# A change to a kernel

A Trainium2 kernel in Tile. Each change is traced through the code before it is run; then its result is given, and at the end why.

## The inputs

From the reference program:

~~~python
D_MODEL = 1024
BATCH = 1
SEQ = 1024
DEPTH = 1
DEC_BATCH = 1
DEC_SEQ = 64
PAST_LEN = 512
CHUNK = 64
LEFT_CHUNKS = 8
BAND = 512
N_HEADS_SB = 8
N_HEADS_CB = 8
HEAD_DIM = 64
WIDTH_SB = 512
WIDTH_CB = 512
REL_CLIP = 128
Q_BLOCK = 128
EPS = 1e-6
NEG_INF = -1e30
ATTN_SCALE = 0.125
IN_COLS = 6144
SPLIT_POINTS = (512, 1024, 1536, 2048, 2560, 3072, 3584, 4096, 5120)
kernel_name = "hybrid_stickbreak_chunkband_stream_step"
_drawn_inputs = setup_inputs
def setup_inputs(seed: int = 0) -> dict:
    key = jax.random.key(seed)
    ks = jax.random.split(key, 14)
    f = jnp.float32
    r = min(BAND, PAST_LEN)
    def nrm(k, shape, scale):
        return jax.random.normal(k, shape, f) * scale
    return {
        "x_prompt": nrm(ks[0], (BATCH, SEQ, D_MODEL), 1.0),
        "x_sample": nrm(ks[1], (DEC_BATCH, DEC_SEQ, D_MODEL), 1.0),
        "cache_sb_k": nrm(ks[2], (DEPTH, DEC_BATCH, PAST_LEN, N_HEADS_SB, HEAD_DIM), 1.0),
        "cache_sb_v": nrm(ks[3], (DEPTH, DEC_BATCH, PAST_LEN, N_HEADS_SB, HEAD_DIM), 1.0),
        "cache_cb_k": nrm(ks[4], (DEPTH, DEC_BATCH, r, N_HEADS_CB, HEAD_DIM), 1.0),
        "cache_cb_v": nrm(ks[5], (DEPTH, DEC_BATCH, r, N_HEADS_CB, HEAD_DIM), 1.0),
        "norm_w": 1.0 + nrm(ks[6], (DEPTH, D_MODEL), 0.05),
        "w_in": nrm(ks[7], (DEPTH, D_MODEL, IN_COLS), D_MODEL ** -0.5),
        "q_norm_w": 1.0 + nrm(ks[8], (DEPTH, HEAD_DIM), 0.05),
        "k_norm_w": 1.0 + nrm(ks[9], (DEPTH, HEAD_DIM), 0.05),
        "rel_bias": nrm(ks[10], (DEPTH, N_HEADS_CB, 2 * REL_CLIP + 1), 0.5),
        "w_proj_sb": nrm(ks[11], (DEPTH, WIDTH_SB, D_MODEL), WIDTH_SB ** -0.5),
        "w_proj_cb": nrm(ks[12], (DEPTH, WIDTH_CB, D_MODEL), WIDTH_CB ** -0.5),
        "w_out": nrm(ks[13], (DEPTH, D_MODEL, D_MODEL), D_MODEL ** -0.5),
    }
def setup_inputs(seed=0):
    import zlib
    import numpy as np
    out = dict(_drawn_inputs(seed))
    spreads = {}
    factors = {'cache_sb_k': 4.589, 'cache_cb_k': 3.275, 'q_norm_w': 8.0, 'rel_bias': 4.11}
    for name, (base, spread) in spreads.items():
        noise = np.random.default_rng([zlib.crc32(name.encode()), seed]).standard_normal(out[name].shape)
        drawn = base * np.exp(spread * noise) if base else spread * noise
        out[name] = jnp.asarray(drawn.astype(out[name].dtype))
    for name, factor in factors.items():
        out[name] = (out[name] * factor).astype(out[name].dtype)
    return out
~~~

## The kernel

This version passes the check below. Parts that the changes do not touch are left out, as marked.

~~~python
from contextlib import ExitStack
import concourse.bass as bass
import concourse.tile as tile
from concourse import mybir
from concourse._compat import with_exitstack
from concourse.masks import make_identity
F32 = mybir.dt.float32
F32R = mybir.dt.float32r
AF = mybir.ActivationFunctionType
OP = mybir.AluOpType
AX = mybir.AxisListType
PS = bass.MemoryType.PSUM
DR = bass.MemoryType.DRAM
D = 1024
KT = 8
NP = 1024
NS = 64
T = NP + NS
NT = 9
PAST = 512
NPAIR = 4
EPS = 1e-6
BIG = 1e30
CH = [(0, 384), (384, 768), (768, 1088)]
HF = T // 2
XC = [(0, 256), (256, HF)]
@with_exitstack
def hybrid_step_kernel(ctx: ExitStack, tc: tile.TileContext, x_prompt, x_sample, c_sbk, c_sbv, c_cbk, c_cbv,
# ... lines 29 to 31 left out
    V, A, G, TE, SP = nc.vector, nc.scalar, nc.gpsimd, nc.tensor, nc.sync
# ... lines 33 to 36 left out
    c_sbk, c_sbv, c_cbk, c_cbv = (a[0, 0].rearrange("t h d -> t (h d)") for a in (c_sbk, c_sbv, c_cbk, c_cbv))
# ... lines 38 to 41 left out
    def rdma(out, in_):
        out, in_ = (a if isinstance(a, bass.AP) else a[:] for a in (out, in_))
        SP.dma_start(out.bitcast(F32), in_.bitcast(F32))
    def rows(t):
        return 128 if t < 8 else NS
    def tok(prompt, sample, t):
        return prompt[t * 128:(t + 1) * 128] if t < 8 else sample[:, :]
    def xc(t):
        return t * 128 if t < 4 else HF + (t - 4) * 128
    def pieces(a, b):
        out = []
        for c0, c1, n0 in ((0, 512, 0), (512, HF, NP), (HF, HF + 512, 512), (HF + 512, T, NP + 32)):
            x, y = max(a, c0), min(b, c1)
            if x < y:
                out.append((x - a, n0 + x - c0, y - x))
        return out
    dram = ctx.enter_context(tc.tile_pool(name="dram", bufs=1, space=DR))
    d_sbv = dram.tile([T, 512], F32, name="d_sbv")
    d_cbv = dram.tile([T, 512], F32, name="d_cbv")
    d_qT = {b: [dram.tile([128, 2, T], F32R, name=f"d_q{b}T{p}") for p in range(NPAIR)] for b in ("sb", "cb")}
    d_kT = {b: [dram.tile([128, 2, T], F32R, name=f"d_k{b}T{p}") for p in range(NPAIR)] for b in ("sb", "cb")}
    d_cT = {b: [dram.tile([128, 2, PAST], F32R, name=f"d_c{b}T{p}") for p in range(NPAIR)] for b in ("sb", "cb")}
    d_z = {b: [dram.tile([128, T], F32, name=f"d_z{b}{p}") for p in range(NPAIR)] for b in ("sb", "cb")}
    d_g = {b: [dram.tile([128, T], F32, name=f"d_g{b}{u}") for u in range(KT)] for b in ("sb", "cb")}
    d_o = {b: [dram.tile([128, T], F32, name=f"d_o{b}{p}") for p in range(NPAIR)] for b in ("sb", "cb")}
    d_rb = [dram.tile([128, 768], F32, name=f"d_rb{h}") for h in range(8)]
    consts = ctx.enter_context(tc.tile_pool(name="consts", bufs=1))
    def pad(pool, n):
        pool.tile([128, n // 4], F32, name=f"pad{n}", bufs=1)
    pad(consts, 96)
    ident = consts.tile([128, 128], F32, name="ident")
    make_identity(nc, ident)
    pad(consts, 64)
    wpool = ctx.enter_context(tc.tile_pool(name="wp", bufs=2))
    class Weights:
        def __init__(self):
            self.src, self.raw, self.sp = {}, {}, {}
        def load(self, key, pool, src, shape, extra="", nx=1):
            raw = pool.tile(shape, F32, name="wraw" + extra, bufs=nx if extra else 2)
            SP.dma_start(raw, src)
            self.raw[key] = (raw, pool, shape, extra)
        def hi(self, key):
            raw, pool, shape, extra = self.raw[key]
            h = pool.tile(shape, F32R, name="whi" + extra, bufs=2)
            A.activation(h, raw, AF.Copy)
            self.sp[key] = (h, None)
        def lo(self, key, eng=None):
            raw, pool, shape, extra = self.raw.pop(key)
            h = self.sp[key][0]
            l = pool.tile(shape, F32R, name="wlo" + extra, bufs=2)
            (eng or G).tensor_tensor(out=l, in0=raw, in1=h[:].bitcast(F32), op=OP.subtract)
            self.sp[key] = (h, l)
        def split(self, key, eng=None):
            self.hi(key)
            self.lo(key, eng)
    W = Weights()
    def load_unit(j):
        c = units[j][1]
        W.load(("u", j), wpool, w_in[:, c:c + 128].rearrange("(k p) n -> p k n", p=128), [128, KT, 128])
    xpool = ctx.enter_context(tc.tile_pool(name="xn", bufs=1, side="right"))
    x0 = xpool.tile([128, 4, T], F32R, name="xa")
    xm = xpool.tile([128, 2, 4, T], F32R, name="xm")
    x3 = xpool.tile([128, 4, T], F32R, name="xb")
    xhl = [[x0[:], xm[:, 0]], [xm[:, 1], x3[:]]]
    def xk(s, k):
        return xhl[s][k // 4][:, k % 4]
# ... lines 108 to 113 left out
    units = [("ev_act", 5120 + 128 * j, (AF.Copy, d_g["cb"][j])) for j in range(KT)]
    def put_t(dst, src):
        A.activation(dst[0], src, AF.Copy)
        V.tensor_tensor(out=dst[1], in0=src, in1=dst[0].bitcast(F32), op=OP.subtract)
    def make_t(tm, pool):
        x = lambda s, h, k, c: xhl[s][h][:, k, c * HF:(c + 1) * HF].bitcast(F32)
        def put(n, k, src):
            put_t([tm[n][s][:, k] for s in range(2)], src)
        def sub(a, b, k):
            d = pool.tile([128, HF], F32, name="d")
            V.tensor_tensor(out=d, in0=x(0, *a[:1], k, a[1]), in1=x(0, *b[:1], k, b[1]), op=OP.subtract)
            V.tensor_tensor(out=d, in0=d, in1=x(1, *a[:1], k, a[1]), op=OP.add)
            V.tensor_tensor(out=d, in0=d, in1=x(1, *b[:1], k, b[1]), op=OP.subtract)
            return d
        def less(h, c, d, k):
            e = pool.tile([128, HF], F32, name="d")
            V.tensor_tensor(out=e, in0=x(0, h, k, c), in1=d, op=OP.subtract)
            V.tensor_tensor(out=e, in0=e, in1=x(1, h, k, c), op=OP.add)
            return e
        def sums_of(k):
            d = sub((0, 1), (0, 0), k)
            yield 0, k, d
            d = less(1, 1, d, k)
            yield 1, k, d
            yield 3, k, less(1, 0, d, k)
            yield 2, k, sub((1, 1), (0, 1), k)
        held = None
# ... lines 141 to 147 left out
    psF = ctx.enter_context(tc.tile_pool(name="af", bufs=2, space=PS))
    with ExitStack() as ph:
        sx = ExitStack()
        natx = sx.enter_context(tc.tile_pool(name="natx", bufs=2))
        pn = ph.enter_context(tc.tile_pool(name="pn", bufs=2, side="right"))
        p1x = ExitStack()
        p1 = p1x.enter_context(tc.tile_pool(name="p1", bufs=2))
        psA = ph.enter_context(tc.tile_pool(name="p1acc", bufs=1, space=PS))
        psT = ph.enter_context(tc.tile_pool(name="p1tr", bufs=2, space=PS))
        psK = ph.enter_context(tc.tile_pool(name="p1k", bufs=1, space=PS))
        TO = [8] + list(range(8))
        NB = [1024, 2560, 2816, 2048, 2304, 1280, 3072, 3328]
        nb = len(NB)
        xts, xns, hl, cks = {}, {}, {}, {}
        def load_x(t):
            xt = p1.tile([128, D], F32, name="xt", bufs=4)
            SP.dma_start(xt[:rows(t)], tok(x_prompt, x_sample, t))
            xts[t] = xt
        def load_nat(i, h):
            W.load((i, h), wpool if h == 0 else natx,
                   w_in[h * 512:(h + 1) * 512, NB[i]:NB[i] + 256].rearrange("(k p) n -> p k n", p=128),
                   [128, 4, 256], "" if h == 0 else "x")
        load_x(8)
        nw = p1.tile([128, D], F32, name="nw", bufs=1)
# ... lines 172 to 177 left out
        half = pn.tile([128, 8], F32, name="half", bufs=1)
        G.memset(half, -0.5)
        wqk = pn.tile([128, 2, 64], F32, name="wqk", bufs=1)
        rbs = {}
        def load_rb():
            rbs[0] = p1.tile([128, 8, 257], F32, name="ck", bufs=1)
            SP.dma_start(rbs[0], rel_bias[0:1].to_broadcast([128, 8, 257]))
        def make_rb(h):
            rb = rbs[0]
            rx = p1.tile([128, 768], F32, name="rx", bufs=3)
            V.tensor_scalar(rx[:, 0:512], rb[:, h, 256:257].to_broadcast([128, 512]), -1.0, None, op0=OP.mult)
            V.tensor_scalar(rx[:, 512:768], rb[:, h, 255::-1], -1.0, None, op0=OP.mult)
            SP.dma_start(d_rb[h], rx)
        def rsqrt(dst, src, scale, n):
            G.tensor_scalar(dst, src, scale, EPS, op0=OP.mult, op1=OP.add)
            G.tensor_tensor(out=dst, in0=dst, in1=half[:src.shape[0], :n], op=OP.pow)
        rst = {}
        def prep_s(t):
            r = rows(t)
            sq = p1.tile([128, D], F32, name="sq", bufs=1)
            ms = p1.tile([128, 1], F32, name="ms", bufs=4)
            rst[t] = p1.tile([128, 1], F32, name="rs", bufs=4)
            A.activation(sq[:r], xts[t][:r], AF.Square, accum_out=ms[:r])
            rsqrt(rst[t][:r], ms[:r], 1.0 / D, 1)
        def prep_a(t):
            r = rows(t)
            xt = xts.pop(t)
            xn = p1.tile([128, D], F32, name="xn", bufs=2)
            for c in (slice(0, 512), slice(512, D)):
                V.scalar_tensor_tensor(xn[:r, c], xt[:r, c], rst[t][:r], nw[:r, c], op0=OP.mult, op1=OP.mult)
            xns[t] = xn
        xs = pn.tile([128, KT, 128], F32R, name="xs", bufs=1)
        def prep_b(t):
            r = rows(t)
            xn = xns.pop(t)
            for hf in range(2):
                pt = psT.tile([128, 4, 128], F32, name="pt")
# ... lines 215 to 225 left out
        def fold(pool, ps):
            n = ps.shape[-1]
            lo = pool.tile([64, 256], F32, name="fl", bufs=1)
            A.activation(lo[:, :n], ps[64:128], AF.Copy)
            V.tensor_tensor(out=lo[:, :n], in0=ps[0:64], in1=lo[:, :n], op=OP.add)
            return lo
        def evac_nat(i, t, ps):
# ... lines 233 to 238 left out
            if grp in (2, 6):
                v = pn.tile([128, 256], F32, name="vst", bufs=3)
# ... lines 241 to 250 left out
            sq = p1.tile([128, 256], F32, name="sqn")
            ms = p1.tile([128, 4], F32, name="msn")
            rs = p1.tile([128, 4], F32, name="rsn", bufs=3)
            qn = p1.tile([128, 4, 64], F32, name="qn", bufs=5)
# ... lines 255 to 272 left out
        def post_nat(i, t, qn):
# ... lines 274 to 277 left out
            if t in (8, 4):
                hl[0] = p1.tile([128, 2, 2, 576], F32R, name="hl", bufs=3)
            h = hl[0]
            pt = psK.tile([128, 2, 128], F32, name="pk")
# ... lines 282 to 294 left out
        def cache_load(b):
            src = c_sbk if b == "sb" else c_cbk
            ck = p1.tile([128, 4, 512], F32, name="ck", bufs=1)
            SP.dma_start(ck, src.rearrange("(t p) c -> p t c", p=128))
            cks[b] = ck
        def cache_pair(b, p):
            pt = psK.tile([128, 4, 128], F32, name="pc")
            for t in range(4):
                TE.transpose(pt[:, t], cks[b][:, t, p * 128:(p + 1) * 128], ident)
            h = p1.tile([128, 2, 512], F32R, name="hc", bufs=1)
            A.activation(h[:, 0], pt[:].rearrange("p t c -> p (t c)"), AF.Copy)
            V.tensor_tensor(out=h[:, 1], in0=pt[:].rearrange("p t c -> p (t c)"), in1=h[:, 0].bitcast(F32),
                            op=OP.subtract)
            rdma(d_cT[b][p], h)
        raws, blk, sums = {}, {}, {}
        def load_raw(n):
            if n >= 2 * len(pairs):
                if n == 2 * len(pairs):
                    load_unit(0)
                return
            i, h = divmod(n, 2)
            c = pairs[i][1]
            own = n % 3 == 2
            raws[n] = (natx if own else wpool).tile([128, 4, 256], F32, name="wrawx" if own else "wraw",
                                                    bufs=1 if own else 2)
            SP.dma_start(raws[n], w_in[h * 512:(h + 1) * 512, c:c + 256].rearrange("(k p) n -> p k n", p=128))
        def presum(n):
# ... lines 322 to 326 left out
            def total(x, y, op):
                d = ws.tile([128, 4, 128], F32, name="ws")
                V.tensor_tensor(out=d, in0=x, in1=y, op=op)
                return d[:]
# ... lines 331 to 338 left out
        def prep(n):
            i, s = divmod(n, 7)
            if i >= len(pairs):
                return
            a, b = slice(0, 128), slice(128, 256)
            r1, r2 = raws[2 * i], raws[2 * i + 1] if s else None
            if s == 0:
                src = r1[:, :, a]
            elif s == 3:
                src = r2[:, :, a]
            elif s == 5:
                src = r2[:, :, b]
            else:
                src = sums[{1: 2, 2: 1, 4: 3, 6: 4}[s]]
            shape = [128, 2, 4, 128]
            if s in (2, 3, 4):
                t = natx.tile(shape, F32R, name="wlox" if s == 3 else "whix", bufs=2)
            else:
                t = wpool.tile(shape, F32R, name="whi" if s in (0, 5) else "wlo", bufs=2)
            A.activation(t[:, 0], src, AF.Copy)
            G.tensor_tensor(out=t[:, 1], in0=src, in1=t[:, 0].bitcast(F32), op=OP.subtract)
            blk[n] = t
            if s == 6:
                load_raw(2 * i + 4)
# ... lines 363 to 373 left out
        for i in range(nb):
            for ti, t in enumerate(TO):
                r = rows(t)
                last = (i, ti) >= (nb - 1, NT - 3)
                ps = (psA if ti % 3 == 2 and not last else psF).tile([128, 512], F32, name="acc")[:, :256]
# ... lines 379 to 425 left out
                if i >= 5 and p1x is not None and not pend and not raw1 and ti >= 3:
                    p1x.close()
                    p1x = None
                    tp = sx.enter_context(tc.tile_pool(name="tp", bufs=1))
                    pad(tp, 64)
                    tms = [[tp.tile([128, 4, HF], F32R, name=f"t{n}{s}") for s in "hl"] for n in range(4)]
                    ws = sx.enter_context(tc.tile_pool(name="ws", bufs=3))
                    tq = ph.enter_context(tc.tile_pool(name="tq", bufs=3))
# ... lines 434 to 463 left out
    with ExitStack() as ph:
        up = ph.enter_context(tc.tile_pool(name="a2u", bufs=3, side="right"))
        psB = ph.enter_context(tc.tile_pool(name="a2p", bufs=1, space=PS))
        LEAD, HB = 5, 4
        later = []
        def soon(n, f):
            later.append([n, f])
        def step():
            for e in later[:]:
                e[0] -= 1
                if e[0] < 0:
                    later.remove(e)
                    e[1]()
        def stores(pair, half, c, src, dst):
            a, b = XC[c]
            for o, n0, n in pieces(half * HF + a, half * HF + b):
                pair(dst[..., n0:n0 + n], src[..., o:o + n])
        def emit(i, w, half, c, src, ps):
# ... lines 482 to 484 left out
            if kind in ("sig", "silu"):
                sg = up.tile([128, 2, 288], F32R, name="hl", bufs=HB)[:, 0].bitcast(F32)
# ... lines 487 to 491 left out
            h = up.tile([128, 2, 288], F32R, name="hl", bufs=HB)
# ... lines 493 to 500 left out
            if ps:
                kf = up.tile([128, 288], F32, name="kf", bufs=2)
                V.tensor_copy(kf[:, :n], src[:, :n])
            def out():
                pt = psF.tile([128, 512], F32, name="acc")
                ko = up.tile([128, 2, 128], F32, name="ko", bufs=4)
# ... lines 507 to 509 left out
                if c == 1:
                    TE.transpose(pt[:32, 256:384], kf[:, 256:288], ident)
                    kos = up.tile([32, 128], F32, name="kos", bufs=2)
                    A.activation(kos, pt[:32, 256:384], AF.Copy)
                    SP.dma_start(o_sbk_s[32 * half:32 * half + 32, cols], kos)
                A.activation(ko[:, :2], pt[:, :256].rearrange("p (t c) -> p t c", c=128), AF.Copy)
                a = half * 512 + c * 256
                SP.dma_start(o_sbk_p[a:a + 256, cols].rearrange("(t q) c -> q t c", q=128), ko[:, :2])
            soon(2 if (w, half) == (0, 1) else 1, out)
        load_raw(2)
        for n in range(2, LEAD):
            prep(n)
            presum(n + 1)
        presum(LEAD)
        right = [lambda s: xhl[s][0][:, :, 0:HF], lambda s: tms[1][s], lambda s: tms[0][s],
                 lambda s: xhl[s][1][:, :, 0:HF], lambda s: tms[2][s], lambda s: tms[3][s],
                 lambda s: xhl[s][1][:, :, HF:T]]
        BANK = "1231223"
        for i in range(len(pairs)):
            bank, s1, u2, u3 = {}, {}, {}, {}
            for s in range(7):
                n = 7 * i + s
                prep(n + LEAD)
                presum(n + LEAD + 1)
                if n + LEAD == 7 * len(pairs) + 2:
                    W.split(("u", 0))
                if n + LEAD == 7 * len(pairs) + 1:
                    load_unit(1)
                step()
                w = blk.pop(n)
                for c, (a, b) in enumerate(XC):
                    m = b - a
                    if s < 3:
                        bank[BANK[s], c] = psB.tile([128, 512], F32, name=f"b{BANK[s]}{c}")
# ... lines 544 to 548 left out
                    if s == 0:
                        s1[c] = up.tile([128, 288], F32, name="s1")
                        A.activation(s1[c][:, :m], ps[:, :m], AF.Copy)
                    elif s in (1, 4):
                        u = up.tile([128, 288], F32, name="u2" if s == 1 else "u3")
# ... lines 554 to 572 left out
    ak = att.enter_context(tc.tile_pool(name="ak", bufs=2))
    pad(ak, 64)
    am = att.enter_context(tc.tile_pool(name="am", bufs=2))
    pad(am, 64)
    psZ = att.enter_context(tc.tile_pool(name="az", bufs=3, space=PS))
    psT = att.enter_context(tc.tile_pool(name="at", bufs=2, space=PS))
    psO = att.enter_context(tc.tile_pool(name="ao", bufs=1, space=PS))
    ab = att.enter_context(tc.tile_pool(name="ab", bufs=1))
    sbx = ExitStack()
    ax = sbx.enter_context(tc.tile_pool(name="axs", bufs=2))
    imp = ax.tile([128, NP], F32, name="imp", bufs=1)
    G.memset(imp[:, 0:896], 0.0)
    V.tensor_copy(imp[:, 896:1024], ident)
    ims = ax.tile([128, 576], F32, name="ims", bufs=1)
    G.memset(ims[:, 0:512], 0.0)
    for h in (slice(0, 64), slice(64, 128)):
        V.tensor_copy(ims[h, 512:576], ident[h, h])
    deferred = []
    def flush(every=False):
        todo = deferred[:]
        deferred.clear()
        for n, f in todo:
            if n <= 0 or every:
                f()
            else:
                deferred.append((n - 1, f))
    def store_later(dst, src):
        deferred.append((0, lambda: SP.dma_start(dst, src)))
    def place_k(dst, src, o0, o1, a, b):
        for hd in range(2):
            for m in range(2):
                rdma(dst[m * 64:m * 64 + 64, hd, a:b], src[hd * 64:hd * 64 + 64, m, o0:o1])
    def place_q(dst, src, o0, o1):
        for hd in range(2):
            c = 64 * hd if o0 == NP else 0
            for dup in range(2):
                rdma(dst[dup * 64:dup * 64 + 64, 2 * hd:2 * hd + 2, c:c + o1 - o0],
                     src[hd * 64:hd * 64 + 64, :, o0:o1])
    SQ, KS, VP, BI, st, wT, zts = {}, {}, {}, {}, {}, {}, {}
    sqs = am.tile([128, 4, 128], F32R, name="sqs", bufs=1)
    G.memset(sqs[:].bitcast(F32), 0.0)
    def alloc_q(key, ci):
        if ci == 3:
            SQ[key, 3] = sqs
        else:
            n = min(CH[ci][1], NP) - CH[ci][0]
            SQ[key, ci] = am.tile([128, 4, n], F32R, name=f"sq{ci}", bufs=2 if ci == 2 else 1)
        return SQ[key, ci]
    def alloc_k(key, s):
        if s:
            KS[key, 1] = ak.tile([128, 2, 576], F32R, name="kss", bufs=1)
        else:
            KS[key, 0] = ak.tile([128, 2, NP], F32R, name="ks", bufs=2)
        return KS[key, s]
    def load_v(b, p):
        src, cache = (d_sbv, c_sbv) if b == "sb" else (d_cbv, c_cbv)
        c = slice(p * 128, (p + 1) * 128)
        vp = am.tile([128, 8, 128], F32, name="vp", bufs=2)
        vs = am.tile([128, 5, 128], F32, name="vs", bufs=1)
        SP.dma_start(vp, src[0:NP, c].rearrange("(t q) c -> q t c", q=128))
        SP.dma_start(vs[:, 0:4], cache[:, c].rearrange("(t q) c -> q t c", q=128))
        SP.dma_start(vs[0:64, 4], src[NP:T, c])
        VP[b, p] = (vp, vs)
    def load_q(b, p, ci):
        x, y = CH[ci] if ci < 3 else (NP, T)
        if ci < 3:
            y = min(y, NP)
        place_q(alloc_q((b, p), ci), d_qT[b][p][:], x, y)
    def load_k(b, p, s):
        if s:
            place_k(alloc_k((b, p), 1), d_cT[b][p][:], 0, 512, 0, 512)
            place_k(KS[(b, p), 1], d_kT[b][p][:], NP, T, 512, 576)
        else:
            place_k(alloc_k((b, p), 0), d_kT[b][p][:], 0, NP, 0, NP)
    def ev_act(func, dst, ci, a, b, ps):
        n = b - a
        sg = am.tile([128, 384], F32, name="sg", bufs=3)
        A.activation(sg[:, :n], ps[:, :n], func)
        for o, n0, m in pieces(a, b):
            store_later(dst[:, n0:n0 + m], sg[:, o:o + m])
    KIND = {"ev_act": ev_act}
    late = {}
    ogq = []
    def og_step(now):
        if ogq and now:
            f, ci, p = ogq.pop(0)
            f("sb", ci, p)
            if f is og_hi and p and ci < 2:
                load_og("sb", ci + 1, late["y"], [p - 1])
            elif f is og_lo and p == NPAIR - 1 and ci < 2:
                load_og("sb", ci + 1, late["y"], [p])
    def run_fill():
        for j, (kind, c, args) in enumerate(units):
            wh, wl = W.sp.pop(("u", j))
            for ci, (a, b) in enumerate(CH):
                ps = psF.tile([128, 512], F32, name="acc")
                for k in range(KT):
                    for n, (w, x) in enumerate(((wh, 0), (wh, 1), (wl, 0))):
                        TE.matmul(ps[:, :b - a], w[:, k], xk(x, k)[:, a:b], start=k == 0 and n == 0,
                                  stop=k == KT - 1 and n == 2)
                        if ci == k == n == 0 and j + 1 == len(units):
                            load_og("sb", 0, late["y"])
                            late["tbx"] = ExitStack()
                            late["tbp"] = late["tbx"].enter_context(tc.tile_pool(name="tbp", bufs=1, side="right"))
                            load_gate(late["tbp"], "gt", 0, d_g["sb"][0:2], 0)
                        if ci == 1 and k == 0 and n == 0:
                            if j + 2 < len(units):
                                load_unit(j + 2)
                            else:
                                load_proj(j + 2 - len(units))
                            W.split(("u", j + 1) if j + 1 < len(units) else ("p", 0))
                        if k == KT - 1 and n == 2:
# ... lines 685 to 691 left out
        late["tbt"] = xpool.tile([128, KT, T], F32, name="xm")
# ... lines 693 to 696 left out
    def og(b, s, p):
        return xhl[s][s][:, p] if b == "sb" else late["og"][s][:, p]
    def tb(u):
        return late["tbt"][:, u]
    def load_proj(i):
        if i < 8:
            w = w_proj_sb if i < 4 else w_proj_cb
            c = (i % 4) * 256
            if i < 4:
                W.load(("p", i), wpool, w[:, c:c + 256].rearrange("(k p) n -> p k n", p=128), [128, 4, 256])
                return
            raw = wpool.tile([128, 4, 256], F32, name="wraw")
            for g in range(2):
                n = 512 * g + 128 * (i - 4)
                SP.dma_start(raw[:, :, 128 * g:128 * g + 128], w[:, n:n + 128].rearrange("(k p) n -> p k n", p=128))
            W.raw["p", i] = (raw, wpool, [128, 4, 256], "")
    ots = {}
    def load_og(b, ci, stage, ps=range(NPAIR)):
        a, e = CH[ci]
        for p in ps:
            if b == "sb":
                ots[ci, p] = stage.tile([128, 384], F32, name="ot", bufs=4)
            elif p % 2 == 0:
                t = stage.tile([128, 2, 384], F32, name="ot", bufs=2)
                ots[ci, p], ots[ci, p + 1] = t[:, 0], t[:, 1]
            SP.dma_start(ots[ci, p][:, :e - a], d_o[b][p][:, a:e])
    def og_hi(b, ci, p):
        a, e = CH[ci]
        A.activation(og(b, 0, p)[:, a:e], ots[ci, p][:, :e - a], AF.Copy)
    def og_lo(b, ci, p):
        a, e = CH[ci]
        ot = ots.pop((ci, p))
        (V if p % 2 else G).tensor_tensor(out=og(b, 1, p)[:, a:e], in0=ot[:, :e - a],
                                          in1=og(b, 0, p)[:, a:e].bitcast(F32), op=OP.subtract)
    def make_og(b, ci):
        for p in range(NPAIR):
            og_hi(b, ci, p)
            og_lo(b, ci, p)
    gts = {}
    def load_gate(pool, name, key, us, ci):
        a, e = CH[ci]
        gts[key] = pool.tile([128, 2, 384], F32, name=name, bufs=2)
        for w, d in enumerate(us):
            SP.dma_start(gts[key][:, w, :e - a], d[:, a:e])
    def proj_sb(pool):
        load = lambda j: j < 12 and load_gate(pool, "gt", j, d_g["sb"][2 * (j // 3):2 * (j // 3) + 2], j % 3)
        for j in range(12):
# ... lines 744 to 752 left out
            for uu in range(2):
                cw = slice(uu * 128, uu * 128 + 128)
                ps = psF.tile([128, 512], F32, name="acc")
# ... lines 756 to 764 left out
    def load_gcb(j):
        if j < 12:
            i, ci = divmod(j, 3)
            load_gate(*((late["tbp"], "gt") if j % 4 < 2 else (late["y"], "ot")), ("cb", j),
                      (d_g["cb"][i], d_g["cb"][i + 4]), ci)
    def sig(j):
        if j < 12:
            a, e = CH[j % 3]
            t = gts["cb", j][:, :, :e - a]
            A.activation(t, t, AF.Sigmoid)
    def proj_cb(j):
# ... lines 776 to 787 left out
        if ci:
            ps = late["psB"].tile([128, 2, 512], F32, name=f"b{ci + 1}")
            pp = [ps[:, uu] for uu in range(2)]
        else:
            pp = [late["psA"].tile([128, 512], F32, name=f"b1{uu}") for uu in range(2)]
# ... lines 793 to 804 left out
    def kept(u, a, e):
        hh, hl = late["h"][u // 4]
        return hh[:, u % 4, a:e], hl[:, u % 4, a:e], tb(u)[:, a:e]
    def keep_hi(j):
        i, ci = divmod(j, 3)
        a, e = CH[ci]
        for u, z in ((i, 512), (i + 4, NP)):
            if a < min(e, z):
                hh, _, f = kept(u, a, min(e, z))
                A.activation(hh, f, AF.Copy)
    def keep_lo(j):
        i, ci = divmod(j, 3)
        a, e = CH[ci]
        for u, z in ((i, 512), (i + 4, NP)):
            if a < min(e, z):
                hh, hl, f = kept(u, a, min(e, z))
                G.tensor_tensor(out=hl, in0=f, in1=hh.bitcast(F32), op=OP.subtract)
    def sums_h(k):
        f, tk = late["tbt"], late["tk"][k]
        x = lambda h, c: f[:, k + 4 * h, 512 * c:512 * c + 512]
        d = [psF.tile([128, 512], F32, name="acc")[:] for _ in range(2)]
        def high(n):
            for j in range(2):
                A.activation(tk[:, 0, n + j], d[j], AF.Copy)
        def low(n):
            for j in range(2):
                V.tensor_tensor(out=tk[:, 1, n + j], in0=d[j], in1=tk[:, 0, n + j].bitcast(F32), op=OP.subtract)
# ... lines 832 to 836 left out
        V.tensor_tensor(out=d[1], in0=x(1, 1), in1=d[0], op=OP.subtract)
        V.tensor_tensor(out=d[0], in0=x(1, 0), in1=d[1], op=OP.subtract)
# ... lines 839 to 845 left out
    def fill(n):
        n += owed[0]
        owed[0] = 0
        while n > 0:
            if prog[0] == len(units) - 2 and "sb" not in late:
                owed[0] = n
                return
            v = next(gen, None)
            if not v:
                return
            n -= 1
    seq = [(b, p, t, hd) for b in ("sb", "cb") for p in range(NPAIR) for t in [8] + list(range(8))
           for hd in range(2) if t < 8 or hd == 0]
    def band(b, t):
        if t == 8:
            return 0, 576
        if b == "sb":
            return 0, (t + 1) * 128
        k0 = max(0, t - 4)
        return k0, (t + 1 - k0) * 128
    def qk(i):
        b, p, t, hd = seq[i]
# ... lines 868 to 871 left out
        be = am.tile([128, NP], F32, name="be", bufs=4)
# ... lines 873 to 876 left out
        if b == "sb":
            kp = ax.tile([128, NP + 2], F32, name="kp", bufs=3)
            G.memset(kp[:r, n:n + 1], 0.0)
        else:
            kp = am.tile([128, 4], F32, name="sm", bufs=6)
            bt = BI[2 * p + hd] if t < 8 else BI["s", p]
            off = 0 if t == 8 else 640 - n
        for j, (x, y) in enumerate(hs):
            z = psZ.tile([128, 512], F32, name="z")
# ... lines 886 to 888 left out
            for e, h in parts:
                TE.matmul(z[:, :m], s[:, e, q0:q0 + 128], ks[:, h, o + x:o + y], start=e == parts[0][0],
                          stop=e == parts[-1][0])
            if b == "sb":
                A.activation(kp[:r, x:y], z[:r, :m], AF.Sigmoid, scale=-0.125)
                A.activation(be[:r, x:y], z[:r, :m], AF.Sigmoid, scale=0.125)
            else:
                V.tensor_tensor_reduce(be[:r, x:y], z[:r, :m], bt[:r, off + x:off + y], 1.0,
                                       BIG if j == 0 else kp[:r, j - 1:j], OP.add, OP.min, kp[:r, j:j + 1])
        st[i] = (be, kp)
    def soft(i):
        n = band(*seq[i][::2])[1]
        be, kp = st[i]
        j = 1 if n > 512 else 0
        A.activation(be[:, :n], be[:, :n], AF.Exp, bias=kp[:, j:j + 1], scale=-1.0, accum_out=kp[:, 2:3])
    def mid(i):
        b, p, t, hd = seq[i]
        r = 128
        k0, n = band(b, t)
        be, kp = st[i]
        if b == "sb":
            im = ims[:] if t == 8 else imp[:, NP - n:NP]
            V.tensor_tensor_scan(kp[:r, n - 1::-1], kp[:r, n - 1::-1], im[:, ::-1], 0.0, op0=OP.mult, op1=OP.add)
            V.tensor_tensor(out=be[:r, :n], in0=be[:r, :n], in1=kp[:r, 1:n + 1], op=OP.mult)
        else:
            V.reciprocal(kp[:r, 3:4], kp[:r, 2:3])
            A.activation(be[:r, :n], be[:r, :n], AF.Copy, scale=kp[:r, 3:4])
    def wbase(b, j):
        return max(0, 2 * j - 4) if b == "cb" and j < 4 else 0
    flip = [0]
    def tr(i):
        b, p, t, hd = seq[i]
        r = 128
        k0, n = band(b, t)
        be, _ = st.pop(i)
# ... lines 924 to 930 left out
        for g, kbs in groups.items():
            wk = (b, p, j, hd, g)
            if wk not in wT:
                wT[wk] = ak.tile([128, 4, 256], F32, name="wT", bufs=4)
            w = wT[wk]
            pt = psT.tile([128, 4, 128], F32, name="pt")
# ... lines 937 to 945 left out
            if m:
                flip[0] += 1
                if b == "sb" or flip[0] % 4 == 0:
                    A.activation(w[:, sl:sl + m, q0:q0 + r], pt[:, :m, :r], AF.Copy)
                else:
                    V.tensor_copy(w[:, sl:sl + m, q0:q0 + r], pt[:, :m, :r])
    def load_z(b, p, j):
        zt = am.tile([128, 256], F32, name="zt", bufs=3)
        nq = 256 if j < 4 else 64
        SP.dma_start(zt[:, :nq], d_z[b][p][:, 256 * j:256 * j + nq])
        zts[b, p, j] = zt
    def av(b, p, j):
        o = psO.tile([128, 256], F32, name="o")
        vp, vs = VP[b, p]
# ... lines 960 to 970 left out
        for si, (kb, c0, c1) in enumerate(steps):
# ... lines 972 to 974 left out
            for hd in range(2):
                TE.matmul(o[hd * 64:hd * 64 + 64, c0:c1], vv[:kr, kb, hd * 64:hd * 64 + 64],
                          wT[b, p, j, hd, s // 4][:kr, s % 4, c0:c1] if j < 4 else
                          wT[b, p, j, 0, s // 4][:kr, s % 4, 64 * hd:64 * hd + 64],
                          start=si == 0, stop=si == len(steps) - 1)
        os = zts.pop((b, p, j))
        V.tensor_tensor(out=os[:, :nq], in0=o[:, :nq], in1=os[:, :nq], op=OP.mult)
        store_later(d_o[b][p][:, 256 * j:256 * j + nq], os[:, :nq])
        for k in [k for k in wT if k[:3] == (b, p, j)]:
            wT.pop(k)
    def prefetch(b, p, t):
        nb_, np_ = (b, p + 1) if p + 1 < NPAIR else ("cb", 0) if b == "sb" else (None, None)
        if t == 8:
            load_q(b, p, 1)
        elif t == 0:
            load_q(b, p, 2)
        if nb_ is None:
            return
        if t == 2:
            load_k(nb_, np_, 0)
        elif t == 3:
            load_k(nb_, np_, 1)
        elif t == 5:
            load_q(nb_, np_, 3)
        elif t == 6:
            load_q(nb_, np_, 0)
        elif t == 7:
            load_v(nb_, np_)
        if b == "cb" and t == 4:
            load_bias(2 * np_)
            load_bias(2 * np_ + 1)
    def load_bias(h):
        bt = ab.tile([128, 640], F32, name="bias", bufs=4)
        src = d_rb[h][0:1, 127:128]
        SP.dma_start(bt, bass.AP(tensor=src.tensor, offset=src.offset, ap=[[767, 128], [1, 640]]))
# ... lines 1010 to 1012 left out
        if h % 2:
            bs = BI["s", h // 2] = ab.tile([128, 576], F32, name="bsm", bufs=1)
# ... lines 1015 to 1019 left out
    for f in (lambda: load_q("sb", 0, 3), lambda: load_k("sb", 0, 0), lambda: load_q("sb", 0, 0),
              lambda: (load_v("sb", 0), load_z("sb", 0, 4)), lambda: None, lambda: None):
# ... lines 1022 to 1024 left out
    FP = 180
    n_sb = 72 * 5 - 24
    n_cb = 72 * (len(units) - 2) - n_sb + FP
    wt = {"sb": lambda n: n, "cb": lambda n: n + 150}
    tot = {b: sum(wt[b](band(b, t)[1]) for bb, p, t, hd in seq if bb == b) for b in ("sb", "cb")}
    amount = {"sb": n_sb, "cb": n_cb}
    acc, emitted = 0.0, 0
    LAG = 3
    avq = []
    for i in range(len(seq) + LAG + 1):
        m = 0
        if i < len(seq):
            b, p, t, hd = seq[i]
            if b == "cb" and p == 0 and t == 8 and hd == 0:
                sbx.close()
                yst = ExitStack()
                late["y"] = yst.enter_context(tc.tile_pool(name="ay", bufs=2))
# ... lines 1042 to 1048 left out
        if i < len(seq):
# ... lines 1050 to 1058 left out
            emitted += m
        if 0 < i <= len(seq) and seq[i - 1][0] == "sb":
            mid(i - 1)
        flush()
        if i < len(seq) and seq[i][:3] == ("cb", 0, 1) and hd == 1:
            late["sb"] = True
        fill(m // 2)
        while avq:
            av(*avq.pop(0))
        if 0 <= i - LAG < len(seq):
            tr(i - LAG)
# ... lines 1070 to 1076 left out
    hp = ctx.enter_context(tc.tile_pool(name="hp", bufs=1))
    wslot = lambda n, dt=F32: hp.tile([128, 4, 256], dt, name=f"wo{n}")
# ... lines 1079 to 1081 left out
    tk = late["tk"] = [hp.tile([128, 2, 4, 512], F32R, name=f"tk{k}") for k in range(3)]
    late["h"] = {0: [hp.tile([128, 4, 512], F32R, name=f"h0{s}") for s in "hl"]}
    m4 = ExitStack()
    gp = m4.enter_context(tc.tile_pool(name="ogc", bufs=1))
    late["og"] = [gp.tile([128, NPAIR, T], F32R, name=f"og{s}") for s in range(2)]
    late["y"] = m4.enter_context(tc.tile_pool(name="p4", bufs=2))
    oraw, oblk, osum = {}, {}, {}
    def w_quarter(i, r, w):
        c = 512 * i + 256 * w
        return w_out[512 * r:512 * r + 512, c:c + 256].rearrange("(k p) n -> p k n", p=128)
    def load_ow(n, pool, name, bufs=None):
        oraw[n] = pool.tile([128, 4, 256], F32, name=name, bufs=bufs)
        SP.dma_start(oraw[n], w_quarter(*n))
    _lp = load_proj
    def load_proj(i):
        if i < 8:
            _lp(i)
        else:
            load_ow((0, i - 8, 0), wpool, "wraw", 2)
    OP_ = [0, 3, 2, 1, 4, "b", 5, 6]
    def prep_o(n, eng=G):
# ... lines 1103 to 1107 left out
        def total(name, x, y, op):
            d = (late["ev"][1][:, 8:12] if name is None
                 else late["ow2"].tile([128, 4, 256], F32, name=name, bufs=1)[:])
            V.tensor_tensor(out=d, in0=x, in1=y, op=op)
            return d
# ... lines 1113 to 1118 left out
        elif s in (4, 6):
# ... lines 1120 to 1122 left out
        if q % 4 < 2:
            h, l = (wpool.tile([128, 4, 256], F32R, name=x, bufs=2) for x in ("whi", "wlo"))
# ... lines 1125 to 1130 left out
    for ci in range(3):
# ... lines 1132 to 1134 left out
        if ci == 2:
# ... lines 1136 to 1138 left out
            late["h"][1] = [xpool.tile([128, 4, T], F32R, name=f"x{s}") for s in "ab"]
# ... lines 1140 to 1145 left out
    psA = late["psA"] = ctx.enter_context(tc.tile_pool(name="o5", bufs=1, space=PS))
    late["psB"] = m4.enter_context(tc.tile_pool(name="p5", bufs=1, space=PS))
# ... lines 1148 to 1171 left out
    psB = ctx.enter_context(tc.tile_pool(name="o6", bufs=1, space=PS))
    ow1 = late["ow"] = ctx.enter_context(tc.tile_pool(name="ow1", bufs=2))
    s1 = [ow1.tile([128, 2, 256], F32, name="s1", bufs=2) for _ in range(2)]
    hs = ow1.tile([128, KT, 128], F32R, name="hs", bufs=1)
    load_ow((0, 0, 1), ow1, "qraw", 2)
    load_ow((0, 1, 1), ow1, "qraw", 2)
    ow = late["ow2"] = ctx.enter_context(tc.tile_pool(name="ow2", bufs=2))
    slots = [ow.tile([128, 2, 256], F32, name="xr", bufs=2) for _ in range(2)]
    osum[1] = wsum[2][:]
    tk.append(ow1.tile([128, 2, 4, 512], F32R, name="tk3", bufs=1))
    def parts_hs():
        f = late["tbt"][:, :, NP:T]
        A.activation(hs[:, :, 0:64], f, AF.Copy)
        G.tensor_tensor(out=hs[:, :, 64:128], in0=f, in1=hs[:, :, 0:64].bitcast(F32), op=OP.subtract)
    def last_sums():
# ... lines 1187 to 1196 left out
        late["ev"] = xpool.tile([128, 34, 256], F32, name="xm")
        late["ev"] = [late["ev"][:, 17 * j:17 * j + 17] for j in range(2)]
    xrs = {}
    def load_r(i, w, half, c=0, eng=A):
        cs = slice(512 * i + 256 * w, 512 * i + 256 * w + 256)
        if half is None:
            xrs[i, w, None, 0] = ow.tile([64, 256], F32, name="xs", bufs=1)
            eng.dma_start(xrs[i, w, None, 0], x_sample[:, cs])
            return
        xr = xrs[i, w, half, c] = slots.pop(0)
        slots.append(xr)
        a = 512 * half + 256 * c
        eng.dma_start(xr, x_prompt[a:a + 256, cs].rearrange("(t q) n -> q t n", q=128))
    def store_y(i, w, half, c, y):
        cs = slice(512 * i + 256 * w, 512 * i + 256 * w + 256)
        a = 512 * half + 256 * c
        A.dma_start(y_p[a:a + 256, cs].rearrange("(t q) n -> q t n", q=128), y)
# ... lines 1214 to 1217 left out
    OB = {0: 1, 1: 2, 2: 3, 3: 1, 4: 2, 5: 2, 6: 3}
# ... lines 1219 to 1221 left out
    def parts():
        ev, ev2 = late["ev"]
        return ([ev[:, 2 * c:2 * c + 2] for c in range(2)], [ev[:, 4 + 2 * c:6 + 2 * c] for c in range(2)],
                [e[:, 12 + 2 * j:14 + 2 * j] for j in range(2) for e in (ev, ev2)])
    for i in range(2):
# ... lines 1227 to 1229 left out
        for q, s in enumerate(OP_):
# ... lines 1231 to 1244 left out
            for c in range(2) if s != "b" else ():
                if s < 3:
                    bank[OB[s], c] = (psB if s else psA).tile([128, 2, 256], F32, name=f"b{OB[s]}{c}")
# ... lines 1248 to 1279 left out
            for s_, wh, wl in ([] if n == 0 else [(0,) + first, (3, wh, wl)] if n == 1 else
# ... lines 1281 to 1283 left out
                if r == 0:
                    sam[w] = (psB.tile([128, 2, 256], F32, name="b20")[:, 0] if n < 2
                              else psF.tile([128, 512], F32, name="acc")[:, :256])
# ... lines 1287 to 1290 left out
                if r == 1:
                    cs = slice(512 * i + 256 * w, 512 * i + 256 * w + 256)
                    lo = ow.tile([64, 256], F32, name="fl", bufs=1)
# ... lines 1294 to 1309 left out
_INS = ['x_prompt', 'x_sample', 'cache_sb_k', 'cache_sb_v', 'cache_cb_k', 'cache_cb_v', 'norm_w', 'w_in',
        'q_norm_w', 'k_norm_w', 'rel_bias', 'w_proj_sb', 'w_proj_cb', 'w_out']
_OUTS = [(1, 1024, 1024), (1, 64, 1024),
         (1, 1, 1024, 8, 64), (1, 1, 1024, 8, 64), (1, 1, 512, 8, 64), (1, 1, 512, 8, 64),
         (1, 1, 64, 8, 64), (1, 1, 64, 8, 64), (1, 1, 64, 8, 64), (1, 1, 64, 8, 64)]
def kernel(**inputs):
# ... lines 1316 to 1321 left out
    for name in _INS:
        a = _np.ascontiguousarray(inputs[name])
        arrays[f"in_{name}_dram"] = a
        args.append(nc.dram_tensor(f"in_{name}_dram", a.shape, mybir.dt.from_np(a.dtype),
                                   kind="ExternalInput").ap())
    for i, shape in enumerate(_OUTS):
        args.append(nc.dram_tensor(f"out_{i}_dram", shape, F32, kind="ExternalOutput").ap())
# ... lines 1329 to 1333 left out
~~~

## The check

Each version is built for the chip and then run in the instruction-level simulator with its race detector on. The run must end, and the outputs must be finite and agree with the reference within bounds. A version can fail by a data race, a semaphore race, a deadlock, NaN or inf, wrong values, a read of memory that it has not written, or a refusal by the build. The simulator fills memory that was never written with NaN and refuses most reads of bytes that still belong to an earlier tile. Tile gives a tile its slot at its first write; tiles of one tag take their slots in the order in which the code first writes them, while other ready work may be reordered; a deadlock over slots is found when the kernel is built. The race detector takes semaphore waits and drains, with what follows from them, as order. Queue order serves between TensorE's matmuls and transposes, except in the row-tile case below; on another engine it does not order a compute instruction's write after an earlier compute instruction's read, whatever the distance. It also counts as data races, when nothing orders them, two engines on one PSUM bank and 32-partition quadrant, reads included; two matmuls from different row tiles of one tiling mode into one bank and quadrant; and two Pool instructions in which different Q7 cores both read or both write the same 16 partitions, the cores being counted from each operand's start partition. A wait on an engine's compute instruction covers its earlier compute instructions. Most reads of SBUF or PSUM bytes last written under another tensor's name are refused, padding included.

## Change 1, to the kernel above

~~~diff
--- before.py
+++ after.py
@@ -57,6 +57,7 @@
         return out
     dram = ctx.enter_context(tc.tile_pool(name="dram", bufs=1, space=DR))
     d_sbv = dram.tile([T, 512], F32, name="d_sbv")
+    d_dv = dram.tile([T + PAST, 512], F32, name="d_dv")
     d_cbv = dram.tile([T, 512], F32, name="d_cbv")
     d_qT = {b: [dram.tile([128, 2, T], F32R, name=f"d_q{b}T{p}") for p in range(NPAIR)] for b in ("sb", "cb")}
     d_kT = {b: [dram.tile([128, 2, T], F32R, name=f"d_k{b}T{p}") for p in range(NPAIR)] for b in ("sb", "cb")}
@@ -516,6 +517,35 @@
                 a = half * 512 + c * 256
                 SP.dma_start(o_sbk_p[a:a + 256, cols].rearrange("(t q) c -> q t c", q=128), ko[:, :2])
             soon(2 if (w, half) == (0, 1) else 1, out)
+        dvs = []
+        def dv_load(r0, rows_, cur, prev, c):
+            a, b = (up.tile([128, 256], F32, name=x, bufs=2) for x in ("dva", "dvb"))
+            if len(prev) == 1 and prev[0] is None:
+                G.memset(a[0:1], 0.0)
+                SP.dma_start(a[1:rows_], cur[0:rows_ - 1, c])
+            else:
+                o = 0
+                for q in prev:
+                    SP.dma_start(a[o:o + q.shape[0]], q[:, c])
+                    o += q.shape[0]
+            SP.dma_start(b[:rows_], cur[:, c])
+            dvs.append((r0, rows_, c, a, b))
+        def dv_sub():
+            r0, r, c, a, b = dvs.pop(0)
+            G.tensor_tensor(out=a[:r], in0=a[:r], in1=b[:r], op=OP.subtract)
+            soon(0, lambda: SP.dma_start(d_dv[r0:r0 + r, c], a[:r]))
+        dv_jobs = []
+        for c in (slice(0, 256), slice(256, 512)):
+            for r0, src, n in ((0, d_sbv, 8), (NP, c_sbv, 4)):
+                for t in range(n):
+                    o = 128 * t
+                    dv_jobs.append((r0 + o, 128, src[o:o + 128], [src[o - 1:o + 127]] if t else [None], c))
+            dv_jobs.append((NP + PAST, NS, d_sbv[NP:T], [c_sbv[PAST - 1:PAST], d_sbv[NP:T - 1]], c))
+        def dv_step():
+            if len(dvs) > 1 or dvs and not dv_jobs:
+                dv_sub()
+            if dv_jobs:
+                dv_load(*dv_jobs.pop(0))
         load_raw(2)
         for n in range(2, LEAD):
             prep(n)
@@ -536,6 +566,8 @@
                 if n + LEAD == 7 * len(pairs) + 1:
                     load_unit(1)
                 step()
+                if i > 1 and n % 2:
+                    dv_step()
                 w = blk.pop(n)
                 for c, (a, b) in enumerate(XC):
                     m = b - a
@@ -582,11 +614,21 @@
     ax = sbx.enter_context(tc.tile_pool(name="axs", bufs=2))
     imp = ax.tile([128, NP], F32, name="imp", bufs=1)
     G.memset(imp[:, 0:896], 0.0)
-    V.tensor_copy(imp[:, 896:1024], ident)
+    V.tensor_tensor_scan(imp[:, 896:1024], ident, ident, 0.0, op0=OP.max, op1=OP.max)
     ims = ax.tile([128, 576], F32, name="ims", bufs=1)
     G.memset(ims[:, 0:512], 0.0)
     for h in (slice(0, 64), slice(64, 128)):
-        V.tensor_copy(ims[h, 512:576], ident[h, h])
+        V.tensor_tensor_scan(ims[h, 512:576], ident[h, h], ident[h, h], 0.0, op0=OP.max, op1=OP.max)
+    vl = ax.tile([128, NPAIR, 16], F32, name="vl", bufs=1)
+    vrow = ax.tile([16, 512], F32, name="vrow", bufs=1)
+    def load_vl():
+        SP.dma_start(vrow[0:8], d_sbv[0:NP].rearrange("(t q) c -> t q c", q=128)[:, 127])
+        SP.dma_start(vrow[8:9], d_sbv[T - 1:T])
+    def make_vl():
+        pt = psT.tile([128, 4, 128], F32, name="pt")
+        for p in range(NPAIR):
+            TE.transpose(pt[:, p, 0:9], vrow[0:9, p * 128:(p + 1) * 128], ident[0:9, 0:9])
+        V.tensor_copy(vl[:, :, 0:9], pt[:, :, 0:9])
     deferred = []
     def flush(every=False):
         todo = deferred[:]
@@ -596,8 +638,8 @@
                 f()
             else:
                 deferred.append((n - 1, f))
-    def store_later(dst, src):
-        deferred.append((0, lambda: SP.dma_start(dst, src)))
+    def store_later(dst, src, n=0):
+        deferred.append((n, lambda: SP.dma_start(dst, src)))
     def place_k(dst, src, o0, o1, a, b):
         for hd in range(2):
             for m in range(2):
@@ -625,13 +667,13 @@
             KS[key, 0] = ak.tile([128, 2, NP], F32R, name="ks", bufs=2)
         return KS[key, s]
     def load_v(b, p):
-        src, cache = (d_sbv, c_sbv) if b == "sb" else (d_cbv, c_cbv)
+        src, cache, n0 = (d_dv, d_dv[NP:NP + PAST], NP + PAST) if b == "sb" else (d_cbv, c_cbv, NP)
         c = slice(p * 128, (p + 1) * 128)
         vp = am.tile([128, 8, 128], F32, name="vp", bufs=2)
         vs = am.tile([128, 5, 128], F32, name="vs", bufs=1)
         SP.dma_start(vp, src[0:NP, c].rearrange("(t q) c -> q t c", q=128))
         SP.dma_start(vs[:, 0:4], cache[:, c].rearrange("(t q) c -> q t c", q=128))
-        SP.dma_start(vs[0:64, 4], src[NP:T, c])
+        SP.dma_start(vs[0:64, 4], src[n0:n0 + NS, c])
         VP[b, p] = (vp, vs)
     def load_q(b, p, ci):
         x, y = CH[ci] if ci < 3 else (NP, T)
@@ -680,7 +722,7 @@
                                 load_unit(j + 2)
                             else:
                                 load_proj(j + 2 - len(units))
-                            W.split(("u", j + 1) if j + 1 < len(units) else ("p", 0))
+                            W.split(("u", j + 1) if j + 1 < len(units) else ("p", 0), None if "sb" in late else V)
                         if k == KT - 1 and n == 2:
                             KIND[kind](*args, ci, a, b, ps)
                             if ci == 2:
@@ -874,10 +916,7 @@
             s, ks, q0 = SQ[key, 3], KS[key, 1], 0
         else:
             s, ks, q0 = SQ[key, t // 3], KS[key, 0], (t % 3) * 128
-        if b == "sb":
-            kp = ax.tile([128, NP + 2], F32, name="kp", bufs=3)
-            G.memset(kp[:r, n:n + 1], 0.0)
-        else:
+        if b == "cb":
             kp = am.tile([128, 4], F32, name="sm", bufs=6)
             bt = BI[2 * p + hd] if t < 8 else BI["s", p]
             off = 0 if t == 8 else 640 - n
@@ -890,12 +929,11 @@
                 TE.matmul(z[:, :m], s[:, e, q0:q0 + 128], ks[:, h, o + x:o + y], start=e == parts[0][0],
                           stop=e == parts[-1][0])
             if b == "sb":
-                A.activation(kp[:r, x:y], z[:r, :m], AF.Sigmoid, scale=-0.125)
-                A.activation(be[:r, x:y], z[:r, :m], AF.Sigmoid, scale=0.125)
+                A.activation(be[:r, x:y], z[:r, :m], AF.Sigmoid, scale=-0.125)
             else:
                 V.tensor_tensor_reduce(be[:r, x:y], z[:r, :m], bt[:r, off + x:off + y], 1.0,
                                        BIG if j == 0 else kp[:r, j - 1:j], OP.add, OP.min, kp[:r, j:j + 1])
-        st[i] = (be, kp)
+        st[i] = (be, kp if b == "cb" else None)
     def soft(i):
         n = band(*seq[i][::2])[1]
         be, kp = st[i]
@@ -908,8 +946,7 @@
         be, kp = st[i]
         if b == "sb":
             im = ims[:] if t == 8 else imp[:, NP - n:NP]
-            V.tensor_tensor_scan(kp[:r, n - 1::-1], kp[:r, n - 1::-1], im[:, ::-1], 0.0, op0=OP.mult, op1=OP.add)
-            V.tensor_tensor(out=be[:r, :n], in0=be[:r, :n], in1=kp[:r, 1:n + 1], op=OP.mult)
+            V.tensor_tensor_scan(be[:r, n - 1::-1], be[:r, n - 1::-1], im[:, ::-1], 0.0, op0=OP.mult, op1=OP.max)
         else:
             V.reciprocal(kp[:r, 3:4], kp[:r, 2:3])
             A.activation(be[:r, :n], be[:r, :n], AF.Copy, scale=kp[:r, 3:4])
@@ -950,7 +987,7 @@
                 else:
                     V.tensor_copy(w[:, sl:sl + m, q0:q0 + r], pt[:, :m, :r])
     def load_z(b, p, j):
-        zt = am.tile([128, 256], F32, name="zt", bufs=3)
+        zt = am.tile([128, 256], F32, name="zt", bufs=4)
         nq = 256 if j < 4 else 64
         SP.dma_start(zt[:, :nq], d_z[b][p][:, 256 * j:256 * j + nq])
         zts[b, p, j] = zt
@@ -978,8 +1015,14 @@
                           wT[b, p, j, 0, s // 4][:kr, s % 4, 64 * hd:64 * hd + 64],
                           start=si == 0, stop=si == len(steps) - 1)
         os = zts.pop((b, p, j))
-        V.tensor_tensor(out=os[:, :nq], in0=o[:, :nq], in1=os[:, :nq], op=OP.mult)
-        store_later(d_o[b][p][:, 256 * j:256 * j + nq], os[:, :nq])
+        if b == "sb":
+            for x in range(0, nq, 128):
+                y = min(x + 128, nq)
+                c = 2 * j + x // 128
+                V.scalar_tensor_tensor(os[:, x:y], o[:, x:y], vl[:, p, c:c + 1], os[:, x:y], op0=OP.add, op1=OP.mult)
+        else:
+            V.tensor_tensor(out=os[:, :nq], in0=o[:, :nq], in1=os[:, :nq], op=OP.mult)
+        store_later(d_o[b][p][:, 256 * j:256 * j + nq], os[:, :nq], 1)
         for k in [k for k in wT if k[:3] == (b, p, j)]:
             wT.pop(k)
     def prefetch(b, p, t):
@@ -1018,12 +1061,13 @@
                                                              ap=[[767, 64], [1, 576]]))
     load_k("sb", 0, 1)
     for f in (lambda: load_q("sb", 0, 3), lambda: load_k("sb", 0, 0), lambda: load_q("sb", 0, 0),
-              lambda: (load_v("sb", 0), load_z("sb", 0, 4)), lambda: None, lambda: None):
+              lambda: (load_v("sb", 0), load_z("sb", 0, 4)), load_vl, lambda: None):
         fill(24)
         flush()
         f()
+    make_vl()
     FP = 180
-    n_sb = 72 * 5 - 24
+    n_sb = 336
     n_cb = 72 * (len(units) - 2) - n_sb + FP
     wt = {"sb": lambda n: n, "cb": lambda n: n + 150}
     tot = {b: sum(wt[b](band(b, t)[1]) for bb, p, t, hd in seq if bb == b) for b in ("sb", "cb")}
@@ -1060,7 +1104,7 @@
         if 0 < i <= len(seq) and seq[i - 1][0] == "sb":
             mid(i - 1)
         flush()
-        if i < len(seq) and seq[i][:3] == ("cb", 0, 1) and hd == 1:
+        if i == len(seq) // 2 + LAG + 2:
             late["sb"] = True
         fill(m // 2)
         while avq:
~~~

### Trace

1. The diff, hunk by hunk.
- `d_dv`: DRAM tile, 1600 x 512.
- `dv_load`, `dv_sub`, `dv_jobs`, `dv_step`: tags `dva` and `dvb` in `up`, 2 x 1024 bytes each.
- `if i > 1 and n % 2: dv_step()` in the pairs loop.
- `imp` and `ims` are built by max scans. New: `vl`, `vrow`, `load_vl`, `make_vl` (`psT` tag `pt`).
- `store_later` takes a delay. `load_v("sb")` reads `d_dv`.
- `W.split` may use V for the subtraction.
- `qk` and `mid`: `kp` and the second sigmoid go for "sb"; one in-place scan on `be`.
- `zt` has 4 slots; `av` adds `vl`; its stores are delayed by one.
- `load_vl` takes a startup place, then `make_vl()`; `late["sb"]` is set by another condition.

2. Is the new formula the same sum? Formerly the scan gave S=0 past the diagonal q and S[q]=1, then products of (1-beta). The weight be[j]*S[j+1] equals S[j+1]-S[j] for j<q. Summing by parts over n keys gives v[n-1]*S[n] + sum S[j]*(v[j-1]-v[j]), with v[-1]=0 and S[n]=1. This needs S=1 for every j>=q.

3. Does the mask give that? `V.tensor_tensor_scan(imp[:, 896:1024], ident, ident, 0.0, op0=OP.max, op1=OP.max)` is a running maximum, so row q holds 1 from column q on. In `mid`, `op0=OP.mult, op1=OP.max` over reversed `be` gives 1 down to j=q, then products, since earlier mask columns are 0 and sigmoids are not negative. Terms j>=q telescope to v[q-1]-v[n-1], and the added v[n-1] leaves v[q-1]. For t=8, rows 0:64 and 64:128 use `ident[h, h]`, width 64 in columns 512:576, so n=576. Both scan inputs start in one quadrant. The algebra closes.

4. Does `vl` hold v[n-1]? `[:, 127]` of the (t q) view yields rows 127, 255, ..., 1023 in `vrow[0:8]`; `vrow[8:9]` is row 1087, the last sample key. Each transpose takes [9,128] with a 9x9 identity and writes 128 partitions by 9 columns. The copy reads only 0:9, all written. In `av`, `c = 2 * j + x // 128` gives 0,1 for j=0, 6,7 for j=3, and 8 for j=4 with y=64. Partition hd*64+d of `vl[:, p]` matches the output rows. The scalar-tensor form computes (o+vl)*z with one PSUM tensor input, as the Trainium skill's PSUM page requires of VectorE. Legal.

5. `dv_jobs`: per column half 8+4+1 jobs, 26 in all. Prompt t=0: memset of `a[0:1]`, then rows 1:128 from `cur[0:127]`. Prompt t=4: previous rows 511:639. Last: one row `c_sbv[511:512]` plus 63 sample rows, 64 together, at rows 1536:1600. `load_v` reads 0:1024, 1024:1536 and `n0:n0+NS` = 1536:1600. All 1600 rows by both halves are covered. Cache t=0 also starts from zero, right for the sample sequence.

6. Are there enough steps? The columns that neither `NB` (2048) nor `units` (1024) take are 3072, hence 12 pairs and n up to 83. Odd n from 15 to 83 makes 35 calls. Loads fill calls 1 to 26, subtractions calls 3 to 28; call 28 is n=69. `soon(0, ...)` issues each store at the next `step()`, n=70. All are stored before attention loads `d_dv`, and the DRAM tile's writes and reads are tracked.

7. Slots of `dva`: call 3 subtracts job 0, queues its store for a later step, then writes job 2's tile in job 0's slot. In code order that write precedes job 0's store. Is this a deadlock? The store needs only the subtraction, and is not a first write of that tag. Ready work may be reordered ahead of the load that lacks a slot, so store 0 can run and release it. The load's readiness is not needed by the store. `dvb` is freed by the subtraction. This does not form a cycle, though it depends on reordering.

8. Pool instructions: memset on partition 0 and subtractions on 0:128 or 0:64, every operand starting at partition 0, so the core mapping agrees. The DMA fills rows from 1. Rows 64:128 of the 64-row tile are not read.

9. Space in `up`: printed sizes in that phase are 672+24576+69632+20480+69696+6144+27008 = 218208, plus 4096 = 222304 bytes. The passing code's attention phase with `kp`, summed as 94880+37376+128+57536+12544+18712, is 221176, over the skill's approximate 208 KiB. Hence the effective limit here is above that figure, evidently nearer the 224 KiB of the partition (229376). Against that, 7072 bytes remain, less unseen tags. The total cannot be formed completely because lines are left out. No refusal follows.

10. Attention space: removal of 3 x 4104 bytes exceeds the added 256+2048+1024. After `sbx.close()` only the 1024 of `zt` remains as growth; printed pools with `ot` and `gt` make about 215776. That is below the old peak.

11. Is `vl` read after its pool closes? The sequence has 136 entries; `sbx.close()` runs at i=68. The last "sb" `tr(67)` is at i=70, so its `av` is at 71 and reads `vl`. `mid(67)` likewise uses `imp` after the close at i=68. Releases follow all accessors, and the printed first `ay` write, `load_og("sb", 0, late["y"])`, is gated until `late["sb"]`. That `av` precedes it.

12. The delayed store: `av` at 71 queues n=1; flush at 72 requeues it, flush at 73 issues it. `len(seq) // 2 + LAG + 2` = 73, tested after that flush and before `fill`. The last "sb" `d_o` store therefore precedes its load. The final "cb" store is queued after the last flush in the printed loop (i=139); the draining call is among lines left out, and `flush(every=True)` exists for it. This stays open, without evidence of a fault.

13. `qk`/`mid`/`tr`: `st[i]` holds (be, None); `tr` ignores the second item, and `soft` concerns "cb". Four `be` slots cover i-3 to i. The scan reads and writes one reversed pattern, as the former `kp` scan did. The V subtraction has the same operands and dtypes as in `put_t`; dependencies are generated by name. The removed `kp` blocks leave no reader.

14. Precision: S lies in [0,1], and differences of v are of order one, in F32 matmuls, so the regrouping costs rounding only. Extreme logits drive S to 0 or 1 without inf.

15. Weighing: no certain fault was found. The riskiest new access is the write of `dva` before the store of its former tenant; it is closed by the store's dependence on `G.tensor_tensor(out=a[:r], ...)` alone. Space in `up` and the final flush are lesser doubts. The forecast is a pass.

Verdict before the run: it passes the check (chance of passing: 80 in 100).

### Result

The version deadlocked.

~~~text
DeadlockException: Deadlock detected!
Tile dva_4083 (needed by I-4085, InstDMACopy from kernel.py::529) is waiting for a slot of tag 'dva' (without tag= or offset=, a tile's tag is its name) of pool 'a2u' (bufs=2); all of that tag's slots are held by dva_3905, dva_3976.
Tile ko_4277 (needed by I-4280, InstActivation from kernel.py::516) is waiting for a slot of tag 'ko' (without tag= or offset=, a tile's tag is its name) of pool 'a2u' (bufs=4); all of that tag's slots are held by ko_4123, ko_4129, ko_4180, ko_4186.
If the tiles on a line above must be live at the same time, raise bufs= for their tag or give some of them another tag.
  line 1373, in kernel: with _tile.TileContext(nc) as tc:
~~~

## Trying a fix

`dva_4083` is job 2's `a`, whose first write is the load at line 529; `dva_3905` and `dva_3976`, likely jobs 0 and 1, hold both slots. At n = 19 `dv_step` runs `dv_sub`, which only queues job 0's store with `soon(0, ...)`, and then issues job 2's load at once. The store comes at the next `step()`, behind that load on SP. The load needs the slot that this store frees. Step 7 saw the order but relied on reordering. The `ko` line is likely a consequence: its four slots await SP stores behind the stuck load. The repair can put the store ahead of the load in the code. Queueing the load with `soon` after the store does so, keeps the store's delay and needs no third slot in a nearly full `up`.

~~~diff
--- before.py
+++ after.py
@@ -546,5 +546,6 @@
                 dv_sub()
             if dv_jobs:
-                dv_load(*dv_jobs.pop(0))
+                job = dv_jobs.pop(0)
+                soon(0, lambda: dv_load(*job))
         load_raw(2)
         for n in range(2, LEAD):
~~~

`step()` runs due entries in list order, so each store precedes the load that takes its slot. Loads fall at n = 16 to 66, subtractions at 19 to 69, stores at 20 to 70, inside the loop that ends at 83. No bytes are added. Remaining risks are faults hidden by the deadlock, such as in the left-out final flush with the stores delayed by one. They leave a pass likely, not sure. Chance of passing: 77 in 100.

The patched version passed the check.

The pass bears out that emitting the store ahead of the load that reuses its slot cures the fault; the patched version was not run on a chip. The `ko` reading is not tested separately. Given up is some lead: job k's load now comes three values of n before its subtraction, not four. A third `dva` slot or a direct store in `dv_sub` would likely serve too, at a cost in bytes or in the store's delay; neither was run.

## Why change 1 failed

The deciding rule is about issue order: a tile's slot is taken at its first write, so where `tc.manual_schedule()` fixes the written order, as in this kernel, whatever releases the slot's earlier tile has to be emitted before that write when both are DMAs on SP. That the scheduler did not take the later store past the waiting load follows from the deadlock and from the pass of a patch that changes only where the loads are emitted. Before the change these tags and the `d_dv` store did not exist, so there was no such pair.

On a chip. The build stops while the instructions are being ordered, so no program exists and nothing reaches a chip.

The trace in hindsight. Step 7 found the exact place, then closed it wrongly. It wrote "Ready work may be reordered ahead of the load that lacks a slot, so store 0 can run and release it", without checking which engine issues each. "The load's readiness is not needed by the store" left out that both are issued from SP, with the load emitted first.

Step 15 named this as the riskiest access but closed it because the store depends on the subtraction alone, which leaves out the store's place behind the load on SP. Step 9 left the space total open; the patched version keeps the same `up` tags and builds, so space was no fault. The final flush left open in step 12 is unchanged in the patched version, which passed, so it was no fault for the check.

To carry over. When a change defers a tile's last use through a callback inside `tc.manual_schedule()`, list slots against uses in emission order: the use that frees a slot should be emitted before the first write that reuses it on the same engine. Inside `tc.manual_schedule()`, do not count on the scheduler to take a later SP store past an SP load that lacks a slot.
